# A change to a kernel

A Trainium2 kernel in raw Bass. Each change is traced through the code before it is run; then its result is given, and at the end why.

## The inputs

From the reference program:

~~~python
D_MODEL = 1024
BATCH = 1
SEQ = 512
DEPTH = 1
DEC_BATCH = 1
DEC_SEQ = 32
PAST_LEN = 128
CHUNK = 64
Q_BLOCK = 128
H_A = 8
DH_A = 64
WA = H_A * DH_A
H_B = 8
DK_B = 64
DV_B = 128
QK_B = H_B * DK_B
V_B = H_B * DV_B
CONV_W = 4
CONV_DIM = 2 * QK_B + V_B
N_GROUPS = 4
EXPERTS_PER_GROUP = 8
N_EXPERTS = N_GROUPS * EXPERTS_PER_GROUP
TOP_K = 2
D_EXPERT = 512
MOE_BLOCK = 128
EPS = 1e-6
IN_SPLITS = (WA, WA, WA, H_A, QK_B, QK_B, V_B, H_B, H_B, V_B, D_MODEL, D_MODEL)
D_IN = 3 * WA + H_A + 2 * QK_B + V_B + 2 * H_B + V_B + 2 * D_MODEL
kernel_name = "fox_gdn_hier_moe_streaming_step"
_drawn_inputs = setup_inputs
def setup_inputs(seed: int = 0) -> dict:
    key = jax.random.key(seed)
    ks = jax.random.split(key, 32)
    f32 = jnp.float32
    L = DEPTH
    def nrm(k, shape, scale):
        return jax.random.normal(k, shape, f32) * scale
    def gain(k, shape):
        return 1.0 + 0.05 * jax.random.normal(k, shape, f32)
    dt = jnp.exp(jax.random.uniform(ks[13], (L, H_B), f32, math.log(0.001), math.log(0.1)))
    return {
        "x_prompt": nrm(ks[0], (BATCH, SEQ, D_MODEL), 1.0),
        "x_sample": nrm(ks[1], (DEC_BATCH, DEC_SEQ, D_MODEL), 1.0),
        "cache_fox_k": nrm(ks[2], (L, DEC_BATCH, PAST_LEN, H_A, DH_A), 1.0),
        "cache_fox_v": nrm(ks[3], (L, DEC_BATCH, PAST_LEN, H_A, DH_A), 1.0),
        "cache_fox_logf": jax.nn.log_sigmoid(1.0 + jax.random.normal(ks[4], (L, DEC_BATCH, PAST_LEN, H_A), f32)),
        "state_gdn": nrm(ks[5], (L, DEC_BATCH, H_B, DK_B, DV_B), 0.1),
        "state_gdn_conv": nrm(ks[6], (L, DEC_BATCH, CONV_W - 1, CONV_DIM), 1.0),
        "g_mix": gain(ks[7], (L, D_MODEL)),
        "w_in": nrm(ks[8], (L, D_MODEL, D_IN), D_MODEL ** -0.5),
        "b_f": 1.0 + 0.1 * jax.random.normal(ks[9], (L, H_A), f32),
        "g_qnorm": gain(ks[10], (L, DH_A)),
        "g_knorm": gain(ks[11], (L, DH_A)),
        "w_conv": nrm(ks[12], (L, CONV_W, CONV_DIM), CONV_W ** -0.5),
        "a_log": jnp.log(jax.random.uniform(ks[14], (L, H_B), f32, 1.0, 16.0)),
        "dt_bias": dt + jnp.log(-jnp.expm1(-dt)),
        "g_onorm": gain(ks[15], (L, DV_B)),
        "b_gate": nrm(ks[16], (L, 2 * D_MODEL), 0.1),
        "w_br_a": nrm(ks[17], (L, WA, D_MODEL), WA ** -0.5),
        "w_br_b": nrm(ks[18], (L, V_B, D_MODEL), V_B ** -0.5),
        "w_out": nrm(ks[19], (L, D_MODEL, D_MODEL), D_MODEL ** -0.5),
        "g_ffn": gain(ks[20], (L, D_MODEL)),
        "w_grp": nrm(ks[21], (L, D_MODEL, N_GROUPS), D_MODEL ** -0.5),
        "b_grp": nrm(ks[22], (L, N_GROUPS), 0.01),
        "w_exp": nrm(ks[23], (L, D_MODEL, N_EXPERTS), D_MODEL ** -0.5),
        "b_exp": nrm(ks[24], (L, N_EXPERTS), 0.01),
        "w_e1": nrm(ks[25], (L, N_EXPERTS, D_MODEL, D_EXPERT), D_MODEL ** -0.5),
        "w_e3": nrm(ks[26], (L, N_EXPERTS, D_MODEL, D_EXPERT), D_MODEL ** -0.5),
        "w_e2": nrm(ks[27], (L, N_EXPERTS, D_EXPERT, D_MODEL), D_EXPERT ** -0.5),
    }
def setup_inputs(seed=0):
    import zlib
    import numpy as np
    out = dict(_drawn_inputs(seed))
    spreads = {}
    factors = {'b_grp': 2.777, 'b_exp': 4.275}
    for name, (base, spread) in spreads.items():
        noise = np.random.default_rng([zlib.crc32(name.encode()), seed]).standard_normal(out[name].shape)
        drawn = base * np.exp(spread * noise) if base else spread * noise
        out[name] = __import__('jax').numpy.asarray(drawn.astype(out[name].dtype))
    for name, factor in factors.items():
        out[name] = (out[name] * factor).astype(out[name].dtype)
    return out
~~~

## The kernel

This version passes the check below. Parts that the changes do not touch are left out, as marked.

~~~python
from contextlib import ExitStack
import concourse.bass as bass
from concourse import mybir
DT = mybir.dt
F32, F32R, I32, U32 = DT.float32, DT.float32r, DT.int32, DT.uint32
ALU = mybir.AluOpType
ACT = mybir.ActivationFunctionType
AX = mybir.AxisListType
D = 1024
KD = D // 128
NS, NP = 32, 512
NT = NS + NP
# ... lines 13 to 15 left out
DV = 128
PAST = 128
WA = H * DH
CONV_CH = 2 * H * DH + H * DV
CONV_W = 4
# ... lines 21 to 26 stand in the diff
EPS = 1e-6
RAWS, OPS = 3, 3
# ... lines 29 to 45 left out
class Marks:
    def __init__(self, sem, names):
        self.sem, self.at, self.made = sem, {n: i + 1 for i, n in enumerate(names)}, 0
# ... lines 49 to 52 left out
    def wait(self, eng, name):
        eng.wait_ge(self.sem, self.at[name])
class Chain:
    def __init__(self, eng, sem, start=0):
        self.eng, self.sem, self.n = eng, sem, start
# ... lines 58 to 61 left out
class Kernel:
# ... lines 63 to 65 left out
        self.live, self.at = [], {}
    def sb(self, name, shape, dt=F32, ctx=None, high=False):
        size = 4
        for n in shape[1:]:
            size *= n
        size = -(-size // 32) * 32
        low, top = -(-self.nc.sbuf_base // 32) * 32, self.nc.sbuf_top // 32 * 32
        at = top - size if high else low
        for a, b in sorted(self.live, reverse=high):
            if (at >= b) if high else (at + size <= a):
                break
            at = min(at, a - size) if high else max(at, b)
        assert low <= at <= top - size, (name, size, sorted(self.live))
        span = (at, at + size)
        self.live.append(span)
        (ctx or self.top).callback(self.live.remove, span)
        self.at[name] = at
        return self.nc.alloc_sbuf_tensor_at(name, shape, dt, offset=at)
    def over(self, name, shape, dt, of, skip=0):
        return self.nc.alloc_sbuf_tensor_at(name, shape, dt, offset=self.at[of] + skip)
    def sem(self, name, ctx=None):
        s = self.nc.alloc_semaphore(name=name)
        if ctx is None:
            self.stage_sems.append(s)
        return s
# ... lines 91 to 98 left out
    def chain(self, eng, which):
        c = self.chains.get(which)
        if c is None:
            c = self.chains[which] = Chain(eng, self.sem("own_" + which, self.top))
        c.eng = eng
        return c
def build(nc, ins, outs):
    k = Kernel(nc, ins, outs)
    k.chains = {}
    with k.top:
        for which in ("vector", "scalar"):
            k.chain(None, which)
        k.gathered = [k.sem(f"b_gathered{s}", k.top) for s in range(RING)]
        k.got = [k.sem(f"y_got{m}", k.top) for m in range(10)]
        k.late = k.sem("late_stores", k.top)
        k.bank = [k.top.enter_context(nc.psum_tensor(f"bank{b}", [128, 512], F32)) for b in range(8)]
        k.table = nc.dram_tensor("token_rows", [NT, D], F32).ap()
# ... lines 116 to 123 left out
        with ExitStack() as mixer:
            k.mixer = mixer
            k.ident, k.ones, k.striu = (k.sb(name, [128, 128]) for name in ("ident", "ones", "striu"))
# ... lines 127 to 131 left out
            with ExitStack() as k.stream_ctx:
# ... lines 133 to 137 left out
                late = {}
# ... lines 139 to 159 left out
                k.sb("late", [128, 2 * KD * NT + 2 * KD * 512], F32, tail)
# ... lines 161 to 170 left out
def start(k):
# ... lines 172 to 192 left out
    xn = k.sb("nt_xn", [128, 2, D], F32, k.stage)
# ... lines 194 to 198 left out
    gain, zeroed = k.sem("nt_gain"), k.sem("nt_zeroed")
# ... lines 200 to 204 left out
    with nc.Block() as block:
        @block.vector
        def _(v):
# ... lines 208 to 210 left out
            nc.vector.memset(k.striu[:], 1.0).then_inc(early, 1)
# ... lines 212 to 231 left out
            v.wait_ge(gain, 16)
# ... lines 233 to 244 left out
        def _(g):
            g.wait_ge(early, 1)
            g.affine_select(out=k.ident[:], in_=k.ident[:], compare_op=ALU.not_equal, fill=1.0, base=0,
                            pattern=[[1, 128]], channel_multiplier=-1).then_inc(ints, 1)
            g.affine_select(out=k.striu[:], in_=k.striu[:], compare_op=ALU.is_gt, fill=0.0, base=0,
                            pattern=[[1, 128]], channel_multiplier=-1).then_inc(ints, 1)
            g.memset(k.first_stream.raw[:, 0], 0.0).then_inc(zeroed, 1)
            g.wait_ge(filled, 1)
            g.affine_select(out=k.triu[:], in_=k.triu[:], compare_op=ALU.is_ge, fill=0.0, base=0,
                            pattern=[[1, 512]], channel_multiplier=-1).then_inc(done, 1)
            g.affine_select(out=k.later_neg[:], in_=k.later_neg[:], compare_op=ALU.is_ge, fill=NEG, base=0,
                            pattern=[[1, 128]], channel_multiplier=-1).then_inc(done, 1)
            g.affine_select(out=k.causal_neg[:], in_=k.causal_neg[:], compare_op=ALU.is_ge, fill=NEG, base=0,
                            pattern=[[-1, 128]], channel_multiplier=1).then_inc(done, 1)
            pairs = k.selpair[:].rearrange("r p (a m) -> r p a m", a=2)
            for n, base in enumerate((0, -32)):
                if n == 1:
                    g.wait_ge(done, 5)
                g.affine_select(out=k.sel[:], in_=k.sel[:], compare_op=ALU.not_equal, fill=1.0, base=base,
                                pattern=[[-1, 8], [0, 128]], channel_multiplier=1).then_inc(done, 1)
                g.affine_select(out=pairs, in_=pairs, compare_op=ALU.not_equal, fill=1.0, base=base,
                                pattern=[[-2, 4], [-1, 2], [0, 64]], channel_multiplier=1).then_inc(done, 1)
# ... lines 267 to 270 left out
        def _(sp):
            for t, (c0, n) in enumerate(TILES):
                src = i["x_sample"][0] if t == 0 else i["x_prompt"][0, 128 * (t - 1):128 * t, :]
                sp.dma_start(x[0:n, t, :], src).then_inc(x_loaded[t], 16)
                if t == 0:
                    sp.dma_start(g_mix[:], i["g_mix"].broadcast_to([128, D])).then_inc(gain, 16)
# ... lines 277 to 281 left out
            with nc.allow_non_contiguous_dma(reason="small parameters"):
# ... lines 283 to 295 left out
                for dst, src in loads:
                    sp.dma_start(dst, src).then_inc(k.small_in, 16)
                k.small_loads = 16 * len(loads)
        @block.scalar
        def _(a):
            c = k.chain(a, "scalar")
            a.wait_ge(early, 1)
            def squares(t):
# ... lines 304 to 306 left out
                nc.scalar.activation(rt[0:n, t:t + 1], stat[0:n, 0, t:t + 1], ACT.Sqrt, bias=k.eps[0:n, :],
                                     scale=1.0 / D).then_inc(rms, 1)
# ... lines 309 to 341 left out
    ctx = k.mixer
# ... lines 343 to 350 left out
    def __init__(self, k, name, chunks, ctx, emptier=None, sems=None, bank=None, behind=None):
# ... lines 352 to 356 left out
        self.hi = k.sem(name + "_hi", sems)
        self.lo = k.sem(name + "_lo", sems)
        self.half = k.sem(name + "_half", sems)
        self.bank = bank or (lambda c, h: k.bank[2 * (c % 2) + h])
# ... lines 361 to 366 left out
        before = sum(1 for j in range(c) if self.emptier[j] == self.emptier[c])
# ... lines 368 to 419 left out
        self.parts, at = {}, 0
# ... lines 421 to 433 left out
    ctx = k.conv_ctx
# ... lines 435 to 447 left out
        logged, rows, turned, copied = (k.sem("sm_" + n) for n in ("logged", "rows", "turned", "copied"))
# ... lines 449 to 580 left out
        T, c = self.items[j][0:2]
# ... lines 582 to 628 left out
    R, A, P4 = range(5), range(2), range(4)
# ... lines 630 to 632 left out
    tiles = lambda r: [0] * 4 if r == 0 else [1, 2, 3, 4]
# ... lines 634 to 645 left out
        sb = lambda name, shape, dt=F32: k.sb("g_" + name, shape, dt, ctx)
# ... lines 647 to 652 left out
        S, Sg = sb("states", [128, 2, 4, DV]), sb("state_grown", [128, 4, DV])
# ... lines 654 to 672 left out
        sem = lambda name: k.sem("g_" + name)
# ... lines 674 to 696 left out
        last_turned, last_kept = sem("last_turned"), sem("last_kept")
        staged = [sem(f"staged{s}") for s in A]
        B = k.bank[2:8]
        V, Ub, O, J = B[0:2], B[2], B[3:5], B[5]
        before, after = lambda t: S[:, (t + 1) % 2], lambda t: S[:, t % 2]
# ... lines 702 to 1126 left out
                def keep(name):
                    for c, h in fill.halves(name):
                        f, i = slice(h * HALF, (h + 1) * HALF), c - c0_ - 8
                        s.wait_ge(s_.half, 2 * c + h + 1)
                        if i >= 2 and h == 0:
                            s.wait_ge(staged[i % 2], 16 * (i // 2))
                        dst = k.fT[:, c - c0_, f] if i < 0 else stage[:, i % 2, f]
                        act(dst, s_.bank(c, h)[:, 0:HALF], ACT.Copy if i < 4 else ACT.Silu).then_inc(s_.emptied_of(c), 1)
                        s_.ahead(s, c, h)
                        if h == 1 and i >= 0:
                            s_.wait_emptied(s, c, 1)
                            s.dma_start(k.vz[i], stage[:, i % 2, :]).then_inc(staged[i % 2], 16)
# ... lines 1139 to 1325 left out
def head_rows(k):
    nc, ctx = k.nc, k.stage
    s_, fT, vt, kTs = k.first_stream, k.fT, k.vt, k.kTs
    sb = lambda name, shape: k.sb("f1_" + name, shape, F32, ctx)
# ... lines 1330 to 1338 left out
    loaded, tk, tv, kc, vc, past, pastc, rest, restc, v_out, v_in, vp_in, gate, hi = (
        k.sem("f1_" + n) for n in ("loaded", "tk", "tv", "kcopy", "vcopy", "past", "pastc", "rest", "restc", "v_out", "v_in", "vp_in",
                                   "gate", "hi"))
# ... lines 1342 to 1344 left out
    with nc.Block() as block:
# ... lines 1346 to 1459 left out
        def _(a):
# ... lines 1461 to 1463 left out
            def keep(name):
                for c, h in fill.halves(name):
                    keep_chunk(c, h)
# ... lines 1467 to 1498 left out
def fox_heads(k):
    nc, ctx = k.nc, k.stage
    s_, fT, vt, vp, kTs = k.first_stream, k.fT, k.vt, k.vp, k.kTs
    A = range(2)
# ... lines 1503 to 1512 left out
    sb = lambda name, shape, dt=F32: k.sb("f_" + name, shape, dt, ctx)
# ... lines 1514 to 1520 left out
    S, T, O, Z = k.bank[2:4], k.bank[4:6], k.bank[6], k.bank[7]
    sides = [(a, f) for a in A for f in (slice(0, SK), slice(SK, NK))]
    with nc.Block() as block:
# ... lines 1524 to 1608 left out
        def _(v):
            own = k.chain(v, "vector")
            def branch(name):
                for c, h in fill.halves(name):
                    if c in BRANCH_B:
# ... lines 1614 to 1616 left out
                        v.wait_ge(s_.half, 2 * c + h + 1)
# ... lines 1618 to 1660 left out
        def _(a):
            def keep(name):
                for c, h in fill.halves(name):
                    if c in GATE_B:
                        b = GATE_B.index(c)
                        if h == 0:
                            s_.wait_emptied(a, BRANCH_B[b - 4], 1)
                        keep_gate(k, a, c, h, k.sgb[:, b % 4, :], 8 + b)
                    s_.ahead(a, c, h)
            def spread(p, i):
# ... lines 1671 to 1674 left out
                nc.scalar.activation(ncb[:, p % 2, x, f], Z[:, 0:f.stop - f.start], ACT.Copy).then_inc(biasc, 1)
# ... lines 1676 to 1697 left out
            def high(j):
# ... lines 1699 to 1701 left out
                nc.scalar.activation(k.yah[:, p, c0:c0 + n], O[:, 0:n], ACT.Copy).then_inc(outh, 1)
# ... lines 1703 to 1715 left out
def mixed_rows(k):
    nc, ctx = k.nc, k.stage
# ... lines 1718 to 1722 left out
    with nc.Block() as block:
# ... lines 1724 to 1750 left out
        def _(a):
            for c in range(KD):
# ... lines 1753 to 1759 left out
                for h in range(2):
                    a.wait_ge(s_.half, 2 * (g + 1) + h + 1)
# ... lines 1762 to 1764 left out
                nc.scalar.activation(ms[:, 0, c, :], tmp[:, c % 2, 0:NS], ACT.Copy, scale=0.5).then_inc(high, 1)
# ... lines 1766 to 1768 left out
        def _(v):
            for c in range(KD):
# ... lines 1771 to 1774 left out
                for h in range(2):
                    f = slice(h * HALF, (h + 1) * HALF)
                    v.wait_ge(s_.half, 2 * (g + 1) + h + 1)
# ... lines 1778 to 1787 left out
class OutStream:
    def __init__(self, k, ctx):
# ... lines 1790 to 1794 left out
        self.hi, self.lo, self.used, self.x_loaded = (k.sem("o_" + n, ctx) for n in ("hi", "lo", "used", "x_loaded"))
# ... lines 1796 to 1804 left out
    def split_hi(self, a, j):
# ... lines 1806 to 1808 left out
        self.k.nc.scalar.activation(self.whi[:, j % KD, :], self.raw[:, j % KD, :], ACT.Copy).then_inc(self.hi, 1)
    def split_lo(self, g, j):
        g.wait_ge(self.hi, self.turn[j] + 1)
        self.k.nc.gpsimd.tensor_tensor(self.wlo[:, j % KD, :], self.raw[:, j % KD, :], self.whi[:, j % KD, :].bitcast(F32),
                                       ALU.subtract).then_inc(self.lo, 1)
# ... lines 1814 to 1819 left out
    def first_half(self, pe, d):
        pe.wait_ge(self.lo, self.turn[d] + 1)
# ... lines 1822 to 1824 left out
    def second_half(self, pe, bank, t, first):
        for d in range(KD):
            if first:
                pe.wait_ge(self.lo, self.turn[KD + d] + 1)
# ... lines 1829 to 1833 left out
def expert_tensors(k):
    nc, ctx = k.nc, k.experts
    sem = lambda name: k.sem(name, ctx)
    k.w1, k.w3, k.w2 = [], [], []
    k.w1_loaded, k.w3_loaded, k.w2_loaded = ([sem(f"{w}_loaded{s}") for s in range(RING)] for w in ("w1", "w3", "w2"))
    for s in range(RING - 1):
        k.w1.append(k.sb(f"e_w1_{s}", [128, KD, FE], F32, k.rings))
        k.w3.append(k.sb(f"e_w3_{s}", [128, KD, FE], F32, k.rings))
        k.w2.append(k.sb(f"e_w2_{s}", [128, FE // 128, D], F32, k.rings))
    s, size = RING - 1, 4 * KD * FE
# ... lines 1844 to 1861 stand in the diff
    k.br = k.sb("b_router", [128, NL], F32, k.routing)
def load_router(k, sp):
    with k.nc.allow_non_contiguous_dma(reason="router columns"):
        for dst, src in ((k.wr[:, :, 0:GROUPS], k.i["w_grp"][0].rearrange("(k p) n -> p k n", p=128)),
# ... lines 1866 to 1870 left out
            sp.dma_start(dst, src).then_inc(k.router_loaded, 16)
# ... lines 1872 to 1874 left out
def load_weights(k, sp, name, tiles, loaded, e, slot):
    src = expert_matrix(k, name, e).rearrange("(p k) n -> p (k n)", p=128)
    sp.dma_start(tiles[slot][:].rearrange("p k n -> p (k n)"), src).then_inc(loaded[slot], 16)
# ... lines 1878 to 1880 left out
def load_down(k, sp, e, slot):
    src = expert_matrix(k, "w_e2", e).rearrange("(a p b) n -> p a (b n)", a=2, p=128)
    sp.dma_start(k.w2[slot][:].rearrange("p (a b) n -> p a (b n)", a=2), src).then_inc(k.w2_loaded[slot], 16)
def project_and_choose(k):
    nc, ctx, o = k.nc, k.stage, k.out_stream
    V = nc.vector
# ... lines 1887 to 1893 stand in the diff
    made, padded, zeroed, based, weighed, added0, added1, squared, rms, normed, tabled, turned, moved, scored, biased, chosen, \
        counted, ranked, listed, projected, cleared, tabulated, inverted = (k.sem("c_" + n) for n in (
            "made", "padded", "zeroed", "based", "weighed", "added0", "added1", "squared", "rms", "normed", "tabled", "turned", "moved",
            "scored", "biased", "chosen", "counted", "ranked", "listed", "projected", "cleared", "tabulated", "inverted"))
    sums = both[:, 0:2, :].rearrange("p a e -> p (a e)")
    P, TA, TB, L, C, S = k.bank[0:2], k.bank[2], k.bank[3], k.bank[4:6], k.bank[6], k.bank[7]
    slot = lambda i: i % 2 if i < 4 else 2
    tiles = [(i, t, TILES[t][0], TILES[t][1]) for i, t in enumerate(ORDER)]
    with nc.Block() as block:
# ... lines 1903 to 1916 left out
            load_down(k, sp, RING - 1, RING - 1)
        @block.gpsimd
# ... lines 1919 to 1928 stand in the diff
                if i == 4:
# ... lines 1930 to 1938 stand in the diff
        def _(a):
            def move(i, n, h, bank):
# ... lines 1941 to 1952 left out
                nc.scalar.activation(junk[0:n, :], k.x[0:n, t, 0:512], ACT.Square, accum_out=s0[0:n, t:t + 1]).then_inc(squared, 1)
                a.wait_ge(squared, i + 1)
# ... lines 1955 to 1961 stand in the diff
                    a.wait_ge(projected, 5)
# ... lines 1963 to 1967 left out
                nc.scalar.activation(rt[0:n, t:t + 1], s1[0:n, t:t + 1], ACT.Sqrt, bias=s0[0:n, t:t + 1],
                                     scale=1.0 / D).then_inc(rms, 1)
# ... lines 1970 to 1979 left out
        def _(pe):
# ... lines 1981 to 2001 left out
            def count(i, n):
# ... lines 2003 to 2006 left out
                nc.tensor.matmul(C[0:n, 0:NE], k.striu[0:n, 0:n], both[0:n, slot(i), :], start=(i == 0), stop=True).then_inc(counted, 1)
            def place(i, n):
                pe.wait_ge(ranked, i + 1)
                for j in range(2):
                    at = 2 * NE * (i == 4) + NE * j
# ... lines 2012 to 2041 left out
        def _(v):
# ... lines 2043 to 2045 left out
            V.memset(k.gm[:], 0.0)
# ... lines 2047 to 2059 stand in the diff
            v.wait_ge(squared, 5)
            V.tensor_scalar(s0[:], s0[:], 1.0 / D, EPS, ALU.mult, ALU.add).then_inc(based, 1)
            def ranks(i):
# ... lines 2063 to 2065 left out
                for j in range(2):
                    V.tensor_scalar(b1[0:n, j, :], k.oh[0:n, j, t, :], k.token[0:n, t:t + 1], None, ALU.mult)
                v.wait_ge(counted, i + 1)
                for j in range(2):
                    last = V.tensor_tensor_reduce(out=(tmp, em)[j][0:n, :], in0=k.oh[0:n, j, t, :], in1=C[0:n, 0:NE], scale=1.0, scalar=0.0,
# ... lines 2071 to 2077 stand in the diff
                    c(V.tensor_scalar(em[0:n, :], r1[1][0:n, 0:NE], k.oh[0:n, 1, t, 0:1], None, ALU.mult))
                    c(V.scalar_tensor_tensor(out=k.first_oh[:, 0:NE], in0=r1[0][0:n, 0:NE], scalar=k.oh[0:n, 0, t, 0:1],
                                             in1=em[0:n, :], op0=ALU.mult, op1=ALU.add))
                    c(V.tensor_scalar(em[0:n, :], r1[1][0:n, NE:SLOTS], k.oh[0:n, 1, t, 0:1], None, ALU.mult))
                    c(V.scalar_tensor_tensor(out=k.first_oh[:, NE:SLOTS], in0=r1[0][0:n, NE:SLOTS], scalar=k.oh[0:n, 0, t, 0:1],
                                             in1=em[0:n, :], op0=ALU.mult, op1=ALU.add))
            for i, t, c0, n in tiles:
# ... lines 2085 to 2109 left out
                V.tensor_tensor(both[rows, slot(i), :], k.oh[rows, 0, t, :], k.oh[rows, 1, t, :], ALU.add).then_inc(chosen, 1)
                v.wait_ge(chosen, i + 1)
                op = V.tensor_tensor(run[:, (i + 1) % 2, :], run[:, i % 2, :], both[:, slot(i), :], ALU.add)
                if i < 4:
                    c(op)
                else:
# ... lines 2116 to 2128 stand in the diff
    nc = k.nc
    V = nc.vector
    FH, NF = FE // 2, FE // 128
# ... lines 2132 to 2138 stand in the diff
        xT = k.sb("b_xT", [128, KD, SLOTS], F32, ctx)
        act = k.sb("b_silu", [128, FH], F32, ctx)
        hm = k.sb("b_hidden", [128, FH], F32, ctx)
# ... lines 2142 to 2148 stand in the diff
        blk, more, tv = T("blk", 10), T("more", 10), T("tokens", 2, 5)
        r1 = k.over("m_rank_oh", [128, 10, 2 * SLOTS], F32, "late", 12 * KD * FE + 4 * RING * D)
        last_oh = k.over("m_last_oh", [128, 5, 2 * SLOTS], F32, "late", 12 * KD * FE + 4 * RING * D)
        last_rows = k.over("m_last_rows", [128, 5, 128], F32, "late", 12 * KD * FE + 4 * RING * D + 40 * SLOTS)
        nothing = k.over("b_nothing", [128, D // 2], F32, "c_xn", 2 * D)
        ohw = T("last_weight", 2, 5)
        other = k.over("m_other", [128, 2 * SLOTS], F32, "m_tmp")
        b1, cmpj, ejf = T("blk_oh", 10, MORE), k.over("m_cmpj", [128, MORE, NE], F32, "c_xn"), T("ejf", MORE)
        names = ("index", "turned", "copied", "first", "up", "silu", "hidden", "hturned", "hcopied", "down", "out")
        index, turned, copied, first, up, silu, hidden, hturned, hcopied, down, out = (k.sem("b_" + n) for n in names)
        aimed, targets, diffs, exps, coded, listed, planned, all_in, added, summed = (k.sem("m_" + n) for n in (
            "aimed", "targets", "diffs", "exps", "coded", "listed", "planned", "all_in", "added", "summed"))
        blank, blanked, last_made, last_turned, last_kept, last_in, finished = (k.sem("m_" + n) for n in (
            "blank", "blanked", "last_made", "last_turned", "last_kept", "last_in", "finished"))
        gathered = k.gathered
# ... lines 2164 to 2170 stand in the diff
                eng.wait_ge(sem, value)
        def fetch(g, b, slot, n, prev):
            wait(g, turned, prev + 1)
# ... lines 2174 to 2182 stand in the diff
            nc.gpsimd.tensor_copy(to[:, slot:slot + 1], k.dst[:, bass.ds(column, 1)]).then_inc(aimed, 1)
            g.wait_ge(aimed, b + 1)
            nc.gpsimd.tensor_tensor(spare[:, 2:3], k.one[0:SLOTS, :], k.one[0:SLOTS, :], ALU.add)
            g.indirect_dma_start(out=k.ytok, out_offset=bass.IndirectOffsetOnAxis(ap=to[:, slot:slot + 1], axis=0),
                                 in_=y[:, slot, :], in_offset=None, bounds_check=4 * NT - 1, oob_is_err=False)\
# ... lines 2188 to 2211 stand in the diff
                last.then_inc(made, 1)
            pe.wait_ge(hidden, b + 1)
            for c in range(2):
                last = nc.tensor.transpose(k.bank[3][:, 128 * c:128 * c + 128], hm[:, c:FH:2], k.ident[:])
            last.then_inc(hturned, 1)
            pe.wait_ge(hcopied, b + 1)
            pe.wait_ge(k.w2_loaded[slot], 16 * n + 16)
# ... lines 2219 to 2224 left out
        def scalar_part(a, b, slot, n, prev):
# ... lines 2226 to 2229 left out
            wait(a, stored[slot], 16 * n)
            nc.scalar.activation(y[:, slot, :], k.bank[4][:], ACT.Copy).then_inc(out, 1)
# ... lines 2232 to 2239 stand in the diff
            nc.vector.tensor_tensor(hm[:], act[:], k.bank[2][:, 0:FH], ALU.mult).then_inc(hidden, 1)
            v.wait_ge(hturned, b + 1)
# ... lines 2242 to 2250 left out
        def run_blocks(eng, part, beside=lambda s: None):
# ... lines 2252 to 2254 left out
            eng.wait_ge(planned, 1)
# ... lines 2256 to 2277 left out
        with nc.Block() as block:
            @block.sync
            def _(sp):
                for b in range(RING, 2 * EARLY):
                    loads(sp, b, b, b % RING, b - RING)
                sp.wait_ge(planned, 1)
# ... lines 2284 to 2295 left out
                for m, t in enumerate(ORDER):
                    c0, rows = TILES[t]
                    sp.wait_ge(finished, 2 * m + 2)
                    dst = k.o["y_s"][0] if t == 0 else k.o["y_p"][0, 128 * (t - 1):128 * t, :]
                    sp.dma_start(dst, k.x[0:rows, t, :]).then_inc(summed, 16)
                sp.wait_ge(summed, 80)
                sp.wait_ge(k.late, 16 * 4)
            @block.gpsimd
# ... lines 2304 to 2312 stand in the diff
                    scatter(g, b - RING, b % RING, b - RING)
                g.wait_ge(blank, 1)
                g.indirect_dma_start(out=k.ytok, out_offset=bass.IndirectOffsetOnAxis(ap=k.dst[:, NE - 1:NE], axis=0),
                                     in_=nothing[:], in_offset=None, bounds_check=4 * NT - 1, oob_is_err=False)\
                    .then_inc(blanked, 16)
                g.wait_ge(planned, 1)
# ... lines 2319 to 2335 left out
                nc.gpsimd.tensor_tensor(spare[:, 3:4], k.one[0:SLOTS, :], k.one[0:SLOTS, :], ALU.add).then_inc(all_in, 1)
            @block.tensor
            def _(pe):
                def beside(b):
# ... lines 2340 to 2346 stand in the diff
                        return
                    pe.wait_ge(coded, 1)
# ... lines 2349 to 2355 left out
                pe.wait_ge(last_kept, 1)
# ... lines 2357 to 2366 left out
            def _(a):
                a.wait_ge(diffs, 1)
                nc.scalar.activation(gd[:], gd[:], ACT.Exp).then_inc(exps, 1)
                nc.scalar.activation(e2[:], e2[:], ACT.Exp).then_inc(exps, 1)
# ... lines 2371 to 2388 stand in the diff
                        v.wait_ge(exps, 2)
                        c(V.tensor_reduce(gs[:], gd[:], AX.X, ALU.add))
# ... lines 2391 to 2407 left out
                    if b == 2:
# ... lines 2409 to 2414 left out
                        c(V.scalar_tensor_tensor(out=s_[:], in0=q[:], scalar=-float(SLOTS), in1=pairs(k.rank[:]),
                                                 op0=ALU.mult, op1=ALU.add))
                        c(V.scalar_tensor_tensor(out=blk[:], in0=q[:], scalar=-1.0, in1=obr[:], op0=ALU.add, op1=ALU.add))
                        c(V.tensor_scalar(more[:], q[:], 0.5, None, ALU.is_gt))
# ... lines 2419 to 2425 stand in the diff
                        V.tensor_tensor(b1[:], b1[:], pairs(tv[:]).unsqueeze(2).broadcast_to([128, 10, MORE]), ALU.mult)\
                            .then_inc(coded, 1)
                    if b == 4:
                        c(V.tensor_tensor(cmpj[:], oi[:, 1].unsqueeze(1).broadcast_to([128, MORE, NE]),
# ... lines 2430 to 2460 stand in the diff
                c(V.tensor_tensor(which[:], which[:], S[:, 2 * NE:4 * NE], ALU.add))
                aim(which, NE, k.dst[:, 0:NE]).then_inc(targets, 1)
# ... lines 2463 to 2500 left out
~~~

## The check

Each version is built for the chip and then run in the instruction-level simulator with its race detector on. The run must end, and the outputs must be finite and agree with the reference within bounds. A version can fail by a data race, a semaphore race, a deadlock, NaN or inf, wrong values, a read of memory that it has not written, or a refusal by the build. The simulator fills memory that was never written with NaN and refuses most reads of bytes that still belong to an earlier tile. The race detector takes semaphore waits and drains, with what follows from them, as order. Queue order serves between TensorE's matmuls and transposes, except in the row-tile case below; on another engine it does not order a compute instruction's write after an earlier compute instruction's read, whatever the distance. It also counts as data races, when nothing orders them, two engines on one PSUM bank and 32-partition quadrant, reads included; two matmuls from different row tiles of one tiling mode into one bank and quadrant; and two Pool instructions in which different Q7 cores both read or both write the same 16 partitions, the cores being counted from each operand's start partition. A wait on an engine's compute instruction covers its earlier compute instructions. Most reads of SBUF or PSUM bytes last written under another tensor's name are refused, padding included.

## Change 1, to the kernel above

~~~diff
--- before.py
+++ after.py
@@ -21,6 +21,7 @@
 NCC = CONV_CH // 128
 NE, GROUPS, PER_GROUP, FE = 32, 4, 8, 512
 SLOTS = 64
+SPREAD = SLOTS // 16
 MORE = (2 * NT - 1) // SLOTS
 NB = NE + MORE
 RING = 3
@@ -1844,18 +1845,20 @@
     k.w1.append(k.over(f"e_w1_{s}", [128, KD, FE], F32, "late", 0))
     k.w3.append(k.over(f"e_w3_{s}", [128, KD, FE], F32, "late", size))
     k.w2.append(k.over(f"e_w2_{s}", [128, FE // 128, D], F32, "late", 2 * size))
-    k.xg = k.over("b_rows", [SLOTS, RING, D], F32, "late", 3 * size)
+    k.xg = k.over("b_rows", [128, RING, D // 2], F32, "late", 3 * size)
+    k.halves = k.table.rearrange("t (two n) -> (t two) n", two=2)
     k.router_loaded = sem("router_loaded")
-    k.idx = k.sb("slot_token", [SLOTS, NB], I32, ctx)
+    k.idx = k.sb("slot_token", [128, NB], I32, ctx)
     k.dst = k.sb("slot_target", [128, NB], I32, ctx)
     k.eid = k.sb("more_expert", [1, MORE], I32, ctx)
     k.nmore = k.sb("more_blocks", [1, 1], I32, ctx)
     k.wt = k.sb("token_weight", [128, 5, 2], F32, ctx)
     keep = lambda name, *dims: k.sb("c_" + name, [128] + list(dims), F32, ctx)
     k.lg, k.gm, k.em8, k.rank = keep("logits", 5, NL), keep("gmax", 5, 8), keep("emax", 5, 8), keep("rank", 2, 5)
-    k.oh, k.iota, k.token, k.total = keep("oh", 2, 5, NE), keep("iota", 2 * SLOTS), keep("token", 5), keep("total", NE)
+    k.oh, k.iota, k.token, k.total = keep("oh", 2, 5, NE), keep("iota", NE), keep("token", 5), keep("total", NE)
+    k.slots, k.half = keep("slots", 2 * SLOTS), keep("half", 2)
     k.xn, k.first_oh = keep("xn", D), k.sb("c_first_oh", [NS, SLOTS], F32, ctx)
-    k.first_idx, k.last_tabled = k.sb("c_first_idx", [SLOTS, 1], I32, ctx), sem("last_tabled")
+    k.first_idx, k.last_tabled = k.sb("c_first_idx", [128, 1], I32, ctx), sem("last_tabled")
     k.gain = k.sb("g_ffn_runs", [128, KD], F32, ctx)
     k.gcol = k.sb("g_ffn_cols", [128, KD], F32, k.routing)
     k.wr = k.sb("w_router", [128, KD, NL], F32, k.routing)
@@ -1887,7 +1890,7 @@
     T = lambda name, *dims, dt=F32: k.sb("c_" + name, [128] + list(dims), dt, ctx)
     xn, junk, xT = k.xn, T("squares", 512), [T(f"xT{m}", 4, 128) for m in range(3)]
     s0, s1, rt, rr = T("sum0", 5), T("sum1", 5), T("root", 5), T("rms", 5)
-    iN, token_i = T("iota_i", 2, SLOTS, dt=I32), T("token_i", 5, dt=I32)
+    iN, sN, token_i = T("iota_i", NE, dt=I32), T("slot_i", 2 * SLOTS, dt=I32), T("token_i", 5, dt=I32)
     gi, gf, pen, em, ei, ef = T("gidx", 8, dt=U32), T("gsel", 1), T("penalty", GROUPS), T("em", NE), T("eidx", 8, dt=U32), T("esel", 2)
     both, run, tmp = T("both", 3, NE), T("run", 2, NE), T("tmp", NE)
     r1, b1 = [T(f"rank_oh{j}", 2 * SLOTS) for j in range(2)], T("blk_oh", 2, NE)
@@ -1919,10 +1922,12 @@
         def _(g):
             g.memset(k.wr[:], 0.0).then_inc(padded, 1)
             g.memset(k.br[:], NEG).then_inc(padded, 1)
-            g.iota(iN[:], pattern=[[0, 2], [1, SLOTS]], base=0, channel_multiplier=0).then_inc(made, 1)
-            g.iota(token_i[:], pattern=[[128, 5]], base=-128 - NT, channel_multiplier=1).then_inc(made, 1)
-            g.wait_ge(made, 2)
-            g.iota(token_i[:, 0:1], pattern=[[0, 1]], base=NP - NT, channel_multiplier=1).then_inc(made, 1)
+            g.iota(iN[:], pattern=[[1, NE]], base=0, channel_multiplier=0).then_inc(made, 1)
+            g.iota(sN[:].rearrange("p (a g r) -> p a g r", a=2, r=SPREAD), pattern=[[0, 2], [1, SLOTS // SPREAD], [SLOTS // SPREAD, SPREAD]],
+                   base=0, channel_multiplier=0).then_inc(made, 1)
+            g.iota(token_i[:], pattern=[[256, 5]], base=-256 - 2 * NT, channel_multiplier=2).then_inc(made, 1)
+            g.wait_ge(made, 3)
+            g.iota(token_i[:, 0:1], pattern=[[0, 1]], base=2 * NP - 2 * NT, channel_multiplier=2).then_inc(made, 1)
             for j in (2 * KD - 2, 2 * KD - 1):
                 o.split_lo(g, j)
             for i, t, c0, n in tiles:
@@ -1930,9 +1935,9 @@
                     g.wait_ge(cleared, 1)
                     g.wait_ge(tabled, 64)
                     g.wait_ge(tabulated, 1)
-                    g.indirect_dma_start(out=k.xg[:, 0, :], out_offset=None, in_=k.table[0:NP, :],
+                    g.indirect_dma_start(out=k.xg[:, 0, :], out_offset=None, in_=k.halves[0:2 * NP, :],
                                          in_offset=bass.IndirectOffsetOnAxis(ap=k.first_idx[:], axis=0),
-                                         bounds_check=NP - 1, oob_is_err=False).then_inc(k.gathered[0], 16)
+                                         bounds_check=2 * NP - 1, oob_is_err=False).then_inc(k.gathered[0], 16)
                 g.wait_ge(normed, i + 1)
                 g.dma_start(k.table[ROW0[t]:ROW0[t] + n, :], xn[0:n, :]).then_inc(k.last_tabled if i == 4 else tabled, 16)
         @block.scalar
@@ -1955,7 +1960,7 @@
             move(0, tiles[0][3], 0, TA)
             a.wait_ge(based, 1)
             def clear(s):
-                nc.scalar.activation(k.xg[:, s, :], k.ident[0:SLOTS, SLOTS:SLOTS + 1].broadcast_to([SLOTS, D]), ACT.Copy)\
+                nc.scalar.activation(k.xg[:, s, :], k.striu[:, 0:1].broadcast_to([128, D // 2]), ACT.Copy)\
                     .then_inc(cleared, 1)
             for i, t, c0, n in tiles:
                 if i == 4:
@@ -2047,13 +2052,17 @@
             V.memset(k.em8[:], 0.0)
             V.memset(k.rank[:], 0.0)
             V.memset(k.oh[:], 0.0)
+            for a in range(2):
+                for x in range(2):
+                    V.memset(k.half[64 * a:64 * a + 64, x:x + 1], 2.0 * (x + 1) * NT + a)
             V.memset(both[:], 0.0)
             c(V.memset(run[:], 0.0))
             v.wait_ge(o.x_loaded, 32)
             for i, t, c0, n in tiles:
                 V.tensor_tensor(k.x[0:n, t, 0:512], k.x[0:n, t, 0:512], k.bank[2 + t][0:n, :], ALU.add).then_inc(added0, 1)
-            v.wait_ge(made, 3)
-            V.tensor_copy(k.iota[:].rearrange("p (a s) -> p a s", a=2), iN[:])
+            v.wait_ge(made, 4)
+            V.tensor_copy(k.iota[:], iN[:])
+            V.tensor_copy(k.slots[:], sN[:])
             c(V.tensor_copy(k.token[:], token_i[:]))
             v.wait_ge(k.router_loaded, 16 * 6)
             V.tensor_tensor(k.wr[:], k.wr[:], k.gcol[:].unsqueeze(2).broadcast_to([128, KD, NL]), ALU.mult).then_inc(weighed, 1)
@@ -2071,7 +2080,7 @@
                                                   op0=ALU.mult, op1=ALU.add, accum_out=k.rank[0:n, j, t:t + 1])
                 c(last)
                 for j in range(2):
-                    last = V.tensor_scalar(r1[j][0:n, :], k.iota[0:n, :], k.rank[0:n, j, t:t + 1], None, ALU.is_equal)
+                    last = V.tensor_scalar(r1[j][0:n, :], k.slots[0:n, :], k.rank[0:n, j, t:t + 1], None, ALU.is_equal)
                 last.then_inc(ranked, 1)
                 if i == 4:
                     v.wait_ge(ranked, 5)
@@ -2116,13 +2125,13 @@
                     op.then_inc(chosen, 1)
                 if i == 4:
                     v.wait_ge(listed, 4)
-                    c(V.tensor_copy(sums[0:SLOTS], S[0:SLOTS, 0:2 * NE]))
-                    V.scalar_tensor_tensor(out=k.first_idx[:], in0=sums[0:SLOTS, 0:1], scalar=float(NT),
-                                           in1=sums[0:SLOTS, NE:NE + 1], op0=ALU.add, op1=ALU.add).then_inc(tabulated, 1)
+                    c(V.tensor_copy(sums, S[:, 0:2 * NE]))
+                    V.scalar_tensor_tensor(out=k.first_idx[:], in0=sums[:, 0:1], scalar=k.half[:, 0:1],
+                                           in1=sums[:, NE:NE + 1], op0=ALU.add, op1=ALU.add).then_inc(tabulated, 1)
             ranks(4)
             v.wait_ge(listed, 5)
-            c(V.tensor_tensor(sums[0:SLOTS], sums[0:SLOTS], S[0:SLOTS, 2 * NE:4 * NE], ALU.add))
-            V.scalar_tensor_tensor(out=k.idx[:, 0:NE], in0=sums[0:SLOTS, 0:NE], scalar=float(NT), in1=sums[0:SLOTS, NE:2 * NE],
+            c(V.tensor_tensor(sums, sums, S[:, 2 * NE:4 * NE], ALU.add))
+            V.scalar_tensor_tensor(out=k.idx[:, 0:NE], in0=sums[:, 0:NE], scalar=k.half[:, 0:1], in1=sums[:, NE:2 * NE],
                                    op0=ALU.add, op1=ALU.add)
             c(V.tensor_copy(k.total[:], L[1][:, 0:NE]))
 def expert_blocks(k):
@@ -2132,7 +2141,7 @@
     STEPS, EARLY = NE // RING, 2 * RING
     further = -(-NT // SLOTS)
     with ExitStack() as ctx:
-        at = k.sb("b_index", [SLOTS, RING], I32, ctx)
+        at = k.sb("b_index", [128, RING], I32, ctx)
         to = k.sb("b_target", [128, RING], I32, ctx)
         spare = k.sb("b_spare", [SLOTS, 4], F32, ctx)
         xg = k.xg
@@ -2142,7 +2151,7 @@
         hT = k.sb("b_hiddenT", [128, 2, 128], F32, ctx)
         y = k.sb("b_y", [128, RING, D // 2], F32, ctx)
         T = lambda name, *dims: k.sb("m_" + name, [128] + list(dims), F32, ctx)
-        which, half, second, target = T("sums", 2 * NE), T("half", 1), T("second", NE), T("target", NE)
+        which, second, target = T("sums", 2 * NE), T("second", NE), T("target", NE)
         gd, e2, gs, wa = T("gdiff", 5, GROUPS), T("e2", 5), T("gsum", 5), T("wa", 5)
         full, cmpt, ov, oi, ob = T("full", further - 1), T("cmpt", NE, further - 1), T("over", NE), T("cum", 2, NE), T("before", NE)
         tmp, obr, cmpq, q, s_ = T("tmp", 10, NE), T("obr", 10), T("cmpq", 10, further - 1), T("q", 10), T("s", 10)
@@ -2164,7 +2173,7 @@
         stored = [k.sem(f"b_stored{s}") for s in range(RING)]
         lo, hi = slice(0, 64), slice(64, 128)
         sl = (lo, hi)
-        S, M, R = k.bank[7], k.bank[6], k.bank[5:7]
+        S, M, R, X = k.bank[7], k.bank[6], k.bank[5], (k.bank[0], k.bank[5])
         placed, joined = (k.sem("b_" + n) for n in ("placed", "joined"))
         def wait(eng, sem, value):
             if not isinstance(value, int) or value > 0:
@@ -2174,9 +2183,9 @@
             nc.gpsimd.tensor_copy(at[:, slot:slot + 1], k.idx[:, bass.ds(b, 1)]).then_inc(index, 1)
             g.wait_ge(index, b + 1 - RING)
             nc.gpsimd.tensor_tensor(spare[:, 0:1], k.one[0:SLOTS, :], k.one[0:SLOTS, :], ALU.add)
-            g.indirect_dma_start(out=xg[:, slot, :], out_offset=None, in_=k.table,
+            g.indirect_dma_start(out=xg[:, slot, :], out_offset=None, in_=k.halves,
                                  in_offset=bass.IndirectOffsetOnAxis(ap=at[:, slot:slot + 1], axis=0),
-                                 bounds_check=NT - 1, oob_is_err=False).then_inc(gathered[slot], 16)
+                                 bounds_check=2 * NT - 1, oob_is_err=False).then_inc(gathered[slot], 16)
             g.wait_ge(gathered[slot], 16 * n + 16)
         def scatter(g, b, slot, column):
             g.wait_ge(out, b + 1)
@@ -2188,24 +2197,28 @@
                 .then_inc(stored[slot], 16)
         def turn(pe, b, slot, n):
             pe.wait_ge(gathered[slot], 16 * n + 16)
-            wait(pe, copied, b)
-            nc.tensor.matmul(k.bank[0][:, 0:64], xg[:, slot, 0:128], k.ident[0:64, 0:64], start=True, stop=True)
-            for d in range(1, KD):
-                last = nc.tensor.transpose(k.bank[0][:, 64 * d:64 * d + 64], xg[:, slot, 128 * d:128 * d + 128],
-                                           k.ident[0:64, 0:64])
+            wait(pe, copied, 2 * b)
+            nc.tensor.matmul(X[0][:, 0:64], xg[lo, slot, 0:128], k.ident[lo, lo], start=True, stop=True)
+            nc.tensor.transpose(X[1][:, 0:64], xg[hi, slot, 0:128], k.ident[hi, hi])
+            for d in range(1, 4):
+                for a in range(2):
+                    last = nc.tensor.transpose(X[a][:, 64 * d:64 * d + 64], xg[sl[a], slot, 128 * d:128 * d + 128],
+                                               k.ident[sl[a], sl[a]])
             return last
         def place_first(pe):
             for h in range(2):
-                nc.tensor.matmul(R[h][0:SLOTS, :], k.first_oh[:], k.xn[0:NS, 512 * h:512 * h + 512], start=True, stop=True)\
-                    .then_inc(placed, 1)
-            pe.wait_ge(joined, 2)
+                last = nc.tensor.matmul(R[sl[h], :], k.first_oh[:], k.xn[0:NS, 512 * h:512 * h + 512], start=True, stop=True)
+            last.then_inc(placed, 1)
+            pe.wait_ge(joined, 1)
         def products(pe, b, slot, n, prev):
             turn(pe, b, slot, n).then_inc(turned, 1)
-            pe.wait_ge(copied, b + 1)
+            pe.wait_ge(copied, 2 * b + 1)
             wait(pe, hidden, b)
             for bank, w, loaded, made in ((1, k.w1, k.w1_loaded, first), (2, k.w3, k.w3_loaded, up)):
                 pe.wait_ge(loaded[slot], 16 * n + 16)
                 for d in range(KD):
+                    if bank == 1 and d == 4:
+                        pe.wait_ge(copied, 2 * b + 2)
                     for a in range(2):
                         last = nc.tensor.matmul(k.bank[bank][sl[a], 0:FH], xT[:, d, :], w[slot][:, d, FH * a:FH * a + FH],
                                                 start=(d == 0), stop=(d == KD - 1))
@@ -2232,8 +2245,10 @@
         def vector_part(v, b, slot, n, prev):
             v.wait_ge(turned, b + 1)
             wait(v, up, b)
-            nc.vector.tensor_tensor(xT[:], k.bank[0][:].rearrange("p (k s) -> p k s", k=KD),
-                                    k.gain[:].unsqueeze(2).broadcast_to([128, KD, SLOTS]), ALU.mult).then_inc(copied, 1)
+            for a in range(2):
+                f = slice(4 * a, 4 * a + 4)
+                nc.vector.tensor_tensor(xT[:, f], X[a][:, 0:4 * SLOTS].rearrange("p (k s) -> p k s", k=4),
+                                        k.gain[:, f].unsqueeze(2).broadcast_to([128, 4, SLOTS]), ALU.mult).then_inc(copied, 1)
             v.wait_ge(silu, b + 1)
             v.wait_ge(up, b + 1)
             wait(v, hturned, b)
@@ -2304,9 +2319,9 @@
             def _(g):
                 g.wait_ge(k.last_tabled, 16)
                 for b in range(1, RING):
-                    g.indirect_dma_start(out=xg[:, b, :], out_offset=None, in_=k.table,
+                    g.indirect_dma_start(out=xg[:, b, :], out_offset=None, in_=k.halves,
                                          in_offset=bass.IndirectOffsetOnAxis(ap=k.idx[:, b:b + 1], axis=0),
-                                         bounds_check=NT - 1, oob_is_err=False).then_inc(gathered[b], 16)
+                                         bounds_check=2 * NT - 1, oob_is_err=False).then_inc(gathered[b], 16)
                 g.wait_ge(targets, 1)
                 for b in range(RING, EARLY + RING):
                     fetch(g, b, b % RING, b // RING, b - RING)
@@ -2340,7 +2355,7 @@
                     if b == NE - 2:
                         pe.wait_ge(last_made, 1)
                         for t, (c0, n) in enumerate(TILES):
-                            place = k.bank[5][:, 128 * (t - 1):128 * t] if t else k.bank[6][:, 0:NS]
+                            place = k.bank[6][:, 128 * (t - 1):128 * t] if t else k.bank[7][:, 0:NS]
                             last = nc.tensor.transpose(place, last_oh[0:n, t, :], k.ident[0:n, 0:n])
                         last.then_inc(last_turned, 1)
                     if b != 4:
@@ -2371,18 +2386,17 @@
                 def beside(b):
                     if b == NE - 2:
                         a.wait_ge(last_turned, 1)
-                        nc.scalar.activation(last_rows[:, 1:5, :], k.bank[5][:].rearrange("p (t n) -> p t n", t=4), ACT.Copy)
-                        nc.scalar.activation(last_rows[:, 0, 0:NS], k.bank[6][:, 0:NS], ACT.Copy).then_inc(last_kept, 1)
+                        nc.scalar.activation(last_rows[:, 1:5, :], k.bank[6][:].rearrange("p (t n) -> p t n", t=4), ACT.Copy)
+                        nc.scalar.activation(last_rows[:, 0, 0:NS], k.bank[7][:, 0:NS], ACT.Copy).then_inc(last_kept, 1)
                 run_blocks(a, scalar_part, beside)
             @block.vector
             def _(v):
                 c = k.chain(v, "vector")
                 def aim(bank, n, dst):
-                    c(V.tensor_scalar(second[:, 0:n], bank[:, 0:n], 0.0, -float(NT), ALU.not_equal, ALU.mult))
+                    c(V.tensor_scalar(second[:, 0:n], bank[:, 0:n], 0.0, -2.0 * NT, ALU.not_equal, ALU.mult))
                     c(V.tensor_tensor(target[:, 0:n], second[:, 0:n], bank[:, 0:n], ALU.add))
-                    c(V.tensor_tensor(target[:, 0:n], target[:, 0:n], bank[:, n:2 * n], ALU.add))
-                    c(V.tensor_scalar(target[:, 0:n], target[:, 0:n], 2.0, half[:], ALU.mult, ALU.add))
-                    return V.tensor_copy(dst, target[:, 0:n])
+                    return V.scalar_tensor_tensor(out=dst, in0=target[:, 0:n], scalar=k.half[:, 1:2], in1=bank[:, n:2 * n],
+                                                  op0=ALU.add, op1=ALU.add)
                 def beside(b):
                     pairs = lambda ap: ap.rearrange("p j t -> p (j t)")
                     if b == 0:
@@ -2419,7 +2433,7 @@
                         c(V.tensor_tensor(tv[:], more[:].rearrange("p (j t) -> p j t", j=2),
                                           k.token[:].unsqueeze(1).broadcast_to([128, 2, 5]), ALU.mult))
                     if b == 3:
-                        V.tensor_tensor(r1[:], k.iota[:].unsqueeze(1).broadcast_to([128, 10, 2 * SLOTS]),
+                        V.tensor_tensor(r1[:], k.slots[:].unsqueeze(1).broadcast_to([128, 10, 2 * SLOTS]),
                                         s_[:].unsqueeze(2).broadcast_to([128, 10, 2 * SLOTS]), ALU.is_equal)
                         c(V.tensor_tensor(b1[:], k.iota[:, 0:MORE].unsqueeze(1).broadcast_to([128, 10, MORE]),
                                           blk[:].unsqueeze(2).broadcast_to([128, 10, MORE]), ALU.is_equal))
@@ -2430,31 +2444,28 @@
                                           k.iota[:, 0:MORE].unsqueeze(2).broadcast_to([128, MORE, NE]), ALU.is_le))
                         c(V.tensor_reduce(ejf[:], cmpj[:], AX.X, ALU.add))
                         c(V.tensor_copy(k.eid[:], ejf[0:1, :]))
-                        c(V.tensor_copy(k.nmore[:], oi[0:1, 1, NE - 1:NE]))
                     if b == 5:
                         v.wait_ge(listed, 1)
-                        c(V.tensor_scalar(second[0:SLOTS, 0:MORE], M[0:SLOTS, 0:MORE], float(NT), None, ALU.add))
-                        c(V.tensor_tensor(k.idx[:, NE:], second[0:SLOTS, 0:MORE], M[0:SLOTS, MORE:2 * MORE], ALU.add))
-                        aim(M, MORE, k.dst[:, NE:]).then_inc(planned, 1)
+                        c(V.tensor_copy(which[:, 0:2 * MORE], M[:, 0:2 * MORE]))
+                        V.scalar_tensor_tensor(out=k.idx[:, NE:], in0=which[:, 0:MORE], scalar=k.half[:, 0:1],
+                                               in1=which[:, MORE:2 * MORE], op0=ALU.add, op1=ALU.add)
+                        c(aim(which, MORE, k.dst[:, NE:]))
+                        V.tensor_copy(k.nmore[:], oi[0:1, 1, NE - 1:NE]).then_inc(planned, 1)
                         c(V.tensor_tensor(ohw[:], k.oh[:, :, :, NE - 1], k.wt[:].rearrange("p t j -> p j t"), ALU.mult))
                         for t in range(5):
-                            V.tensor_scalar(last_oh[:, t, :], k.iota[:], k.rank[:, 0, t:t + 1], ohw[:, 0, t:t + 1],
+                            V.tensor_scalar(last_oh[:, t, :], k.slots[:], k.rank[:, 0, t:t + 1], ohw[:, 0, t:t + 1],
                                             ALU.is_equal, ALU.mult)
-                            c(V.tensor_scalar(other[:], k.iota[:], k.rank[:, 1, t:t + 1], ohw[:, 1, t:t + 1],
+                            c(V.tensor_scalar(other[:], k.slots[:], k.rank[:, 1, t:t + 1], ohw[:, 1, t:t + 1],
                                               ALU.is_equal, ALU.mult))
                             last = V.tensor_tensor(last_oh[:, t, :], last_oh[:, t, :], other[:], ALU.add)
                             if t < 4:
                                 c(last)
                         last.then_inc(last_made, 1)
                 v.wait_ge(k.gathered[0], 16)
-                for h in range(2):
-                    f = slice(512 * h, 512 * h + 512)
-                    v.wait_ge(placed, h + 1)
-                    V.tensor_tensor(xg[:, 0, f], xg[:, 0, f], R[h][0:SLOTS, :], ALU.add).then_inc(joined, 1)
+                v.wait_ge(placed, 1)
+                V.tensor_tensor(xg[:, 0, :], xg[:, 0, :], R[:], ALU.add).then_inc(joined, 1)
                 v.wait_ge(k.last_tabled, 16)
                 V.memset(nothing[:], 0.0).then_inc(blank, 1)
-                c(V.memset(half[0:64, :], 4.0 * NT))
-                c(V.memset(half[64:128, :], 4.0 * NT + 1.0))
                 V.tensor_tensor(gd[:], k.lg[:, :, 0:GROUPS], k.gm[:, :, 0:1].broadcast_to([128, 5, GROUPS]), ALU.subtract)
                 V.tensor_tensor(e2[:], k.em8[:, :, 1], k.em8[:, :, 0], ALU.subtract).then_inc(diffs, 1)
                 c(V.tensor_copy(which[:], S[:, 0:2 * NE]))
~~~

### Trace

1. Inventory, in diff order.
 - `SPREAD = 4`.
 - `k.xg` becomes [128, 3, 512]. `k.halves` views the table as [1088, 512]. `k.idx` and `k.first_idx` grow to 128 partitions. `k.iota` shrinks to 32 columns. `k.slots` and `k.half` are new.
 - `iN` is narrowed, `sN` added, and `token_i` doubled; `made` reaches 4.
 - The first gather reads halves; `clear` copies `k.striu` column 0.
 - Vector work: four `k.half` memsets, the `slots` copy, `ranks` on `k.slots`, and `sums` on 128 partitions.
 - Expert stage: `at` is widened, `half` dropped, R becomes bank 5, and X becomes banks 0 and 5.
 - `fetch`, `turn`, `place_first`, `products` and `vector_part` change; `copied` now rises by 2 per block.
 - The last-row transposes move to banks 6 and 7. `aim`, the b = 3, 4 and 5 work and the join are rewritten.

2. Index arithmetic. For t ≥ 1, `token_i` is 256(t-1) + 2p - 1088, that is 2·row - 1088. For t = 0 it is 1024 - 1088 + 2p. `k.half[:, 0]` is 1088 + a and `k.half[:, 1]` is 2176 + a, with a = 1 on partitions 64-127. A used slot gives 2·row + a, which is half a of the row in `k.halves`. An empty slot gives 1088 or 1089, above 1087 (and above 1023 for the first gather), so it is skipped. The doubled tokens keep the same significant digits, so the one-hot matmuls lose nothing new.

3. Targets. Old first choice: 2(tok - 2NT) + 4NT + a = 2tok + a. New: -2NT + (2tok - 2NT) + 4NT + a, the same. Second choice: 2tok - 2NT + 4NT + a = 2tok + 2NT + a in both. Empty: 4NT + a, above `4 * NT - 1`. These agree.

4. Slot permutation. The iota view has a = 2, g = 16, r = 4 and value g + 16r at position 4g + r: 0, 16, 32, 48, 1, ... up to 63. Each of 0..63 occurs once, in both copies. Could one consumer still use natural order? `ranks`, r1 at b = 3, `last_oh` and `other` all use `k.slots`, and `first_oh` comes from r1, so gather, scatter and last rows share one order. MORE = 1087 // 64 = 16, so `k.iota[:, 0:MORE]` fits in 32 columns.

5. Iota ordering. Three iotas bring `made` to 3, `g.wait_ge(made, 3)` precedes the column rewrite, and Vector waits for 4. All start at partition 0, so the Q7 cores match. `slots` and `iota` are followed by `c(V.tensor_copy(k.token...))`, whose wait covers them. The `k.half` memsets are covered by `c(V.memset(run[:], 0.0))`.

6. `clear`. Is column 0 of `striu` zero? The select keeps j - p > 0; at j = 0 that is -p > 0, never true, so fill 0.0 lands everywhere. `striu` is taken from `k.sb` without a context, so it lives in `top`. The clear covers 128 partitions, so `xg[hi]` is written before it is read. Slot s now starts at 2048s bytes past 3·size; the total of 6144 bytes lies inside the former 12288. Slots 1 and 2 use bytes from the former slots 0 and 1. The first clear must be slot 0, since the gather into it waits `cleared` 1, and later clears follow later waits. The clear calls themselves are left out.

7. `sums` on 128 partitions. S is produced from r1, 128 columns wide, so all its rows exist; `which` already copied `S[:, 0:2 * NE]` whole. Overwriting `both` slots 0 and 1 comes after `listed` 4. That follows `ranked` 4, hence `counted` 4, so the count matmuls have read them; i = 4 uses slot 2.

8. Placing and joining. Two K=32 matmuls write `R[0:64]` and `R[64:128]` of bank 5: same rows, different column tiles, disjoint quadrants. The `start=True` of the second clears only its own quadrants, as the Trainium skill's PSUM page states. `placed` on the last covers both. Vector waits `gathered[0]` and `placed` 1, then adds all 512 columns. `nothing` overlays `c_xn` columns 512-1023; its memset follows `placed` 1, after both matmuls have read xn, and `last_tabled` 16.

9. `turn`. Row tile 0 (K=64) writes only bank 0, and row tile 64 writes only bank 5. Different row tiles never share a bank here. Bank 5 at b = 0 follows `joined` 1, when Vector's read of R is finished. The identity blocks `ident[lo, lo]` and `ident[hi, hi]` are diagonal blocks on matching partitions. Would the missing leading matmul in X[1] leave accumulation on stale bits? Bank 3 is filled each block by transposes alone and gives right values, so these transposes overwrite. `turned` sits on the last row-64 transpose; the TensorE page says matmuls complete in program order across tiles, and the check says that the wait covers earlier ones.

10. `copied` counts. b = 0: no wait, then 1, then 2 at d = 4. b = 1: wait 2, then 3 and 4. b = 47: wait 94, then 95 and 96. Each Vector block adds two, chunks 0-3 from X[0] first and 4-7 from X[1]. Matmuls d = 0..3 read only the first half; bank 2 starts after both. `wait(v, up, b)` protects xT from the prior block's reads. Halves of a row are columns 0-511 and 512-1023, so chunk numbers are preserved.

11. Banks at NE-2. Bank 5 is now busy with X, and the last rows use 6 and 7. Vector's reads of M (b = 5) and S (before `targets`) precede `last_made`, which TensorE waits for. ScalarE reads after `last_turned`, and the tail waits `last_kept`. The remaining tail lines are left out.

12. b = 5. `which` is overwritten after many chained waits since the first `aim`, covering its reads. `c(tensor_copy(which))` precedes its readers. Inside `aim`, `second` and `target` are chained. `planned` moves to the `nmore` copy, after `idx` and the waited `dst`, and readers of `nmore` follow `planned`. `out=dst` is int32 with exact integers.

13. `fetch` copies 128 rows of `at`, waits `index`, then gathers; its ending `gathered` wait protects `at` reuse. The `xg` refill waits `turned`. Space grows by roughly 160 bytes persistently and 128 in the stage; the total cannot be formed.

14. Weighing: no fault found. The riskiest access is the row-64 transposes into bank 5 beside R and the old last-row use. It is closed by `pe.wait_ge(joined, 1)`, by `wait(pe, copied, 2 * b)` and by the move to banks 6 and 7. The forecast is a pass, with residual doubt in left-out users of R, `copied` and `iota`.

Verdict before the run: it passes the check (chance of passing: 84 in 100).

### Result

The version passed the check. It also gave the right result on a Trainium2 chip.

## Why change 1 passed

A near version failed with a data race:

~~~text
PsumBankConflict: PSUM bank conflict (core 0): PE WRITE(bank0) and the earlier PE WRITE(bank0) both use PSUM bank 0, partitions 0-31, and nothing orders them: the earlier instruction is PE instruction #4495 and engine PE is only synchronized with PE instructions through #4491. PSUM collision: two Tensor Engine matmuls from different row tiles (stationary operands at SBUF partitions 0 and 64, tiling mode 64x128) write the same PSUM bank quadrant (partitions 0-127 and 0-127) without ordering. The PE array runs different row tiles of one tiling mode concurrently; on trn2 this is NRT error 1004 (PSUM_COLLISION) at 4 or more fp32 columns per matmul and silently wrong sums at 1-2 columns.
[cut]
~~~

From that version to this one:

~~~diff
--- before.py
+++ after.py
@@ -2174,5 +2174,5 @@
         lo, hi = slice(0, 64), slice(64, 128)
         sl = (lo, hi)
-        S, M, R = k.bank[7], k.bank[6], k.bank[5]
+        S, M, R, X = k.bank[7], k.bank[6], k.bank[5], (k.bank[0], k.bank[5])
         placed, joined = (k.sem("b_" + n) for n in ("placed", "joined"))
         def wait(eng, sem, value):
@@ -2198,10 +2198,11 @@
         def turn(pe, b, slot, n):
             pe.wait_ge(gathered[slot], 16 * n + 16)
-            wait(pe, copied, b)
-            nc.tensor.matmul(k.bank[0][:, 0:64], xg[lo, slot, 0:128], k.ident[lo, lo], start=True, stop=True)
-            for d in range(1, KD):
-                a = d // 4
-                last = nc.tensor.transpose(k.bank[0][:, 64 * d:64 * d + 64], xg[sl[a], slot, 128 * (d % 4):128 * (d % 4) + 128],
-                                           k.ident[sl[a], sl[a]])
+            wait(pe, copied, 2 * b)
+            nc.tensor.matmul(X[0][:, 0:64], xg[lo, slot, 0:128], k.ident[lo, lo], start=True, stop=True)
+            nc.tensor.transpose(X[1][:, 0:64], xg[hi, slot, 0:128], k.ident[hi, hi])
+            for d in range(1, 4):
+                for a in range(2):
+                    last = nc.tensor.transpose(X[a][:, 64 * d:64 * d + 64], xg[sl[a], slot, 128 * d:128 * d + 128],
+                                               k.ident[sl[a], sl[a]])
             return last
         def place_first(pe):
@@ -2212,9 +2213,11 @@
         def products(pe, b, slot, n, prev):
             turn(pe, b, slot, n).then_inc(turned, 1)
-            pe.wait_ge(copied, b + 1)
+            pe.wait_ge(copied, 2 * b + 1)
             wait(pe, hidden, b)
             for bank, w, loaded, made in ((1, k.w1, k.w1_loaded, first), (2, k.w3, k.w3_loaded, up)):
                 pe.wait_ge(loaded[slot], 16 * n + 16)
                 for d in range(KD):
+                    if bank == 1 and d == 4:
+                        pe.wait_ge(copied, 2 * b + 2)
                     for a in range(2):
                         last = nc.tensor.matmul(k.bank[bank][sl[a], 0:FH], xT[:, d, :], w[slot][:, d, FH * a:FH * a + FH],
@@ -2243,6 +2246,8 @@
             v.wait_ge(turned, b + 1)
             wait(v, up, b)
-            nc.vector.tensor_tensor(xT[:], k.bank[0][:].rearrange("p (k s) -> p k s", k=KD),
-                                    k.gain[:].unsqueeze(2).broadcast_to([128, KD, SLOTS]), ALU.mult).then_inc(copied, 1)
+            for a in range(2):
+                f = slice(4 * a, 4 * a + 4)
+                nc.vector.tensor_tensor(xT[:, f], X[a][:, 0:4 * SLOTS].rearrange("p (k s) -> p k s", k=4),
+                                        k.gain[:, f].unsqueeze(2).broadcast_to([128, 4, SLOTS]), ALU.mult).then_inc(copied, 1)
             v.wait_ge(silu, b + 1)
             v.wait_ge(up, b + 1)
@@ -2351,5 +2356,5 @@
                         pe.wait_ge(last_made, 1)
                         for t, (c0, n) in enumerate(TILES):
-                            place = k.bank[5][:, 128 * (t - 1):128 * t] if t else k.bank[6][:, 0:NS]
+                            place = k.bank[6][:, 128 * (t - 1):128 * t] if t else k.bank[7][:, 0:NS]
                             last = nc.tensor.transpose(place, last_oh[0:n, t, :], k.ident[0:n, 0:n])
                         last.then_inc(last_turned, 1)
@@ -2382,6 +2387,6 @@
                     if b == NE - 2:
                         a.wait_ge(last_turned, 1)
-                        nc.scalar.activation(last_rows[:, 1:5, :], k.bank[5][:].rearrange("p (t n) -> p t n", t=4), ACT.Copy)
-                        nc.scalar.activation(last_rows[:, 0, 0:NS], k.bank[6][:, 0:NS], ACT.Copy).then_inc(last_kept, 1)
+                        nc.scalar.activation(last_rows[:, 1:5, :], k.bank[6][:].rearrange("p (t n) -> p t n", t=4), ACT.Copy)
+                        nc.scalar.activation(last_rows[:, 0, 0:NS], k.bank[7][:, 0:NS], ACT.Copy).then_inc(last_kept, 1)
                 run_blocks(a, scalar_part, beside)
             @block.vector
~~~

The easiest place to break is `turn`. The gathered rows now fill 128 partitions, so half of the transposes take their stationary operand from partition 0 and half from partition 64: two row tiles, 64 rows by 128 columns. `X = (k.bank[0], k.bank[5])` with `X[a]` gives each row tile its own bank, so the two never write one bank and quadrant.

The near version sent both to `k.bank[0]`, with `a = d // 4`. Its message names that pair: two matmuls with operands "at SBUF partitions 0 and 64, tiling mode 64x128", both in bank 0, with nothing ordering them. Different columns did not help, since the conflict is per bank and quadrant. The rule stands in the message and on the Trainium skill's PSUM page: TensorE queue order is not enough across row tiles of one tiling mode that write one bank and quadrant.

Taking bank 5 goes with three further guards. `pe.wait_ge(joined, 1)` ends Vector's read of `R`. `wait(pe, copied, 2 * b)` holds the next block until both halves are read. The last-row transposes move to banks 6 and 7. In the kernel before the change all transposes read `xg` from partition 0, one row tile, so queue order served.

The trace in hindsight. The forecast was right. Step 9 decided it: "Different row tiles never share a bank here", with step 10's counts of 2, 4 and 96 for `copied`, which recount correctly. Step 2's bounds hold: 1088 and 1089 exceed both 1087 and 1023. Step 13's "roughly 160 bytes persistently and 128 in the stage" recounts from the printed shapes: `k.iota` loses 384 bytes, `k.slots` adds 512 and `k.half` a padded 32, so 160 holds; `iN` loses 384 and `sN` adds 512, so 128 holds. Steps 6 and 11 rested partly on left-out lines (the clear calls, the tail), and step 9 inferred the overwrite from bank 3. The pass settles these for the simulator, and the chip run gave the right result.

To carry over. When a change moves part of a matmul's or transpose's stationary operand to another start partition, check that the different row tiles of one tiling mode write different PSUM banks or quadrants, or are ordered by a wait or an explicit drain, and then recheck every other user of the bank newly taken.
